# Moving the low-half weight splits of the gated-delta projection stage from the Pool engine to the Vector engine

A Trainium2 kernel in raw Bass, reviewed for correctness before it was run.

## The reference

~~~python
import jax, jax.numpy as jnp
from jax import lax
import numpy as np
import math
D_MODEL = 1024
BATCH = 1
SEQ = 512
DEPTH = 1
GRID_W = 64
Q_BLOCK = 128
ROPE_THETA = 10000.0
EPS = 1e-6
H_A = 8
QK_NOPE = 64
QK_ROPE = 32
V_DIM_A = 64
Q_LORA = 256
KV_LORA = 128
H_B = 8
KV_B = 2
HD_B = 64
D_FF = 4 * D_MODEL
PLE_DIM = 256
IN_SPLITS = [Q_LORA, KV_LORA + QK_ROPE, H_B * HD_B, KV_B * HD_B, KV_B * HD_B, D_MODEL, D_MODEL]
D_IN = sum(IN_SPLITS)
def rmsnorm(x, g):
    xf = x.astype(jnp.float32)
    y = xf * lax.rsqrt(jnp.mean(xf * xf, axis=-1, keepdims=True) + EPS)
    return (y * g.astype(jnp.float32)).astype(x.dtype)
def rope_angles(pos, dim):
    inv = ROPE_THETA ** (-jnp.arange(0, dim, 2, dtype=jnp.float32) / dim)
    return pos.astype(jnp.float32)[:, None] * inv[None, :]
def apply_rope(x, ang):
    cos = jnp.cos(ang)[None, :, None, :].astype(x.dtype)
    sin = jnp.sin(ang)[None, :, None, :].astype(x.dtype)
    x1, x2 = jnp.split(x, 2, axis=-1)
    return jnp.concatenate([x1 * cos - x2 * sin, x1 * sin + x2 * cos], axis=-1)
def blocked_attention(q, k, v):
    B, S, Hk, G, dk = q.shape
    nb = S // Q_BLOCK
    qb = q.reshape(B, nb, Q_BLOCK, Hk, G, dk).transpose(1, 0, 2, 3, 4, 5)
    def one_block(qblk):
        s = jnp.einsum("bqhgd,bkhd->bhgqk", qblk, k).astype(jnp.float32)
        pr = jax.nn.softmax(s, axis=-1).astype(v.dtype)
        return jnp.einsum("bhgqk,bkhd->bqhgd", pr, v)
    o = lax.map(one_block, qb)
    return o.transpose(1, 0, 2, 3, 4, 5).reshape(B, S, Hk * G, v.shape[-1])
def first_inputs(seed: int = 0) -> dict:
    key = jax.random.key(seed)
    ks = jax.random.split(key, 24)
    f32 = jnp.float32
    def w(k, shape, fan_in):
        return jax.random.normal(k, shape, f32) * (fan_in ** -0.5)
    def gain(k, shape):
        return 1.0 + 0.05 * jax.random.normal(k, shape, f32)
    L = DEPTH
    return {
        "x": jax.random.normal(ks[0], (BATCH, SEQ, D_MODEL), f32),
        "p": jax.random.normal(ks[1], (DEPTH, BATCH, SEQ, PLE_DIM), f32),
        "g_mix": gain(ks[2], (L, D_MODEL)),
        "w_in": w(ks[3], (L, D_MODEL, D_IN), D_MODEL),
        "g_qa": gain(ks[4], (L, Q_LORA)),
        "w_qb": w(ks[5], (L, Q_LORA, H_A * (QK_NOPE + QK_ROPE)), Q_LORA),
        "g_kva": gain(ks[6], (L, KV_LORA)),
        "w_kvb": w(ks[7], (L, KV_LORA, H_A * (QK_NOPE + V_DIM_A)), KV_LORA),
        "g_qn": gain(ks[8], (L, HD_B)),
        "g_kn": gain(ks[9], (L, HD_B)),
        "w_oa": w(ks[10], (L, H_A * V_DIM_A, D_MODEL), H_A * V_DIM_A),
        "w_ob": w(ks[11], (L, H_B * HD_B, D_MODEL), H_B * HD_B),
        "w_o": w(ks[12], (L, D_MODEL, D_MODEL), D_MODEL),
        "g_mlp": gain(ks[13], (L, D_MODEL)),
        "w_up": w(ks[14], (L, D_MODEL, D_FF), D_MODEL),
        "w_down": w(ks[15], (L, D_FF, D_MODEL), D_FF),
        "g_ple": gain(ks[16], (L, D_MODEL)),
        "w_ple_gate": w(ks[17], (L, D_MODEL, D_MODEL), D_MODEL),
        "w_ple": w(ks[18], (L, PLE_DIM, D_MODEL), PLE_DIM),
        "g_final": gain(ks[19], (D_MODEL,)),
    }
def first_block(x, p, g_mix, w_in, g_qa, w_qb, g_kva, w_kvb, g_qn, g_kn, w_oa, w_ob, w_o,
              g_mlp, w_up, w_down, g_ple, w_ple_gate, w_ple, g_final):
    B, S, D = x.shape
    ROWS = S // GRID_W
    t = jnp.arange(S)
    row = jnp.broadcast_to(jnp.arange(ROWS)[:, None], (ROWS, GRID_W)).reshape(-1)
    col = jnp.broadcast_to(jnp.arange(GRID_W)[None, :], (ROWS, GRID_W)).reshape(-1)
    ang_1d = rope_angles(t, QK_ROPE)
    ang_row = rope_angles(row, HD_B // 2)
    ang_col = rope_angles(col, HD_B // 2)
    split_idx = list(np.cumsum(IN_SPLITS)[:-1])
    scale_a = (QK_NOPE + QK_ROPE) ** -0.5
    scale_b = HD_B ** -0.5
    for i in range(DEPTH):
        h = rmsnorm(x, g_mix[i])
        z = jnp.einsum("bsd,de->bse", h, w_in[i])
        q_lat, kv_lat, qb, kb, vb, gate_a, gate_b = jnp.split(z, split_idx, axis=-1)
        cq = rmsnorm(q_lat, g_qa[i])
        qa = jnp.einsum("bsr,re->bse", cq, w_qb[i]).reshape(B, S, H_A, QK_NOPE + QK_ROPE)
        qa_nope, qa_rope = jnp.split(qa, [QK_NOPE], axis=-1)
        qa_rope = apply_rope(qa_rope, ang_1d)
        c_kv, k_pe = jnp.split(kv_lat, [KV_LORA], axis=-1)
        c_kv = rmsnorm(c_kv, g_kva[i])
        k_pe = apply_rope(k_pe[:, :, None, :], ang_1d)
        kva = jnp.einsum("bsr,re->bse", c_kv, w_kvb[i]).reshape(B, S, H_A, QK_NOPE + V_DIM_A)
        ka_nope, va = jnp.split(kva, [QK_NOPE], axis=-1)
        qa_full = (jnp.concatenate([qa_nope, qa_rope], axis=-1) * scale_a)[:, :, :, None, :]
        ka_full = jnp.concatenate([ka_nope, jnp.broadcast_to(k_pe, (B, S, H_A, QK_ROPE))], axis=-1)
        oa = blocked_attention(qa_full, ka_full, va).reshape(B, S, H_A * V_DIM_A)
        ya = jnp.einsum("bse,ed->bsd", oa, w_oa[i])
        qb = rmsnorm(qb.reshape(B, S, H_B, HD_B), g_qn[i])
        kb = rmsnorm(kb.reshape(B, S, KV_B, HD_B), g_kn[i])
        vb = vb.reshape(B, S, KV_B, HD_B)
        qr, qc = jnp.split(qb, 2, axis=-1)
        qb = jnp.concatenate([apply_rope(qr, ang_row), apply_rope(qc, ang_col)], axis=-1)
        kr, kc = jnp.split(kb, 2, axis=-1)
        kb = jnp.concatenate([apply_rope(kr, ang_row), apply_rope(kc, ang_col)], axis=-1)
        qb = (qb * scale_b).reshape(B, S, KV_B, H_B // KV_B, HD_B)
        ob = blocked_attention(qb, kb, vb).reshape(B, S, H_B * HD_B)
        yb = jnp.einsum("bse,ed->bsd", ob, w_ob[i])
        merged = jax.nn.sigmoid(gate_a) * ya + jax.nn.sigmoid(gate_b) * yb
        x = x + jnp.einsum("bsd,de->bse", merged, w_o[i])
        h2 = rmsnorm(x, g_mlp[i])
        u = jax.nn.relu(jnp.einsum("bsd,df->bsf", h2, w_up[i]))
        x = x + jnp.einsum("bsf,fd->bsd", u * u, w_down[i])
        h3 = rmsnorm(x, g_ple[i])
        gate = jax.nn.sigmoid(jnp.einsum("bsd,de->bse", h3, w_ple_gate[i]))
        x = x + gate * jnp.einsum("bsk,kd->bsd", p[i], w_ple[i])
    return rmsnorm(x, g_final)
DEPTH_2 = 2
N_A_LAYERS = DEPTH_2 // 2
N_B_LAYERS = DEPTH_2 - N_A_LAYERS
GDN_HEADS = 8
GDN_DK = 128
GDN_DV = 128
GDN_QK_WIDTH = GDN_HEADS * GDN_DK
GDN_V_WIDTH = GDN_HEADS * GDN_DV
GDN_CONV = 4
GDN_CHUNK = 64
GDN_IN_WIDTH = 2 * GDN_QK_WIDTH + 2 * GDN_V_WIDTH + 2 * GDN_HEADS
FOX_HEADS = 16
FOX_HD = 64
FOX_WIDTH = FOX_HEADS * FOX_HD
FOX_QBLOCK = 128
KV_WIDTH = 2 * FOX_WIDTH + FOX_HEADS
D_FF_2 = int(math.ceil(8 * D_MODEL / 3 / 256) * 256)
RMS_EPS = 1e-6
def rms_norm(x, w):
    xf = x.astype(jnp.float32)
    y = xf * lax.rsqrt(jnp.mean(xf * xf, axis=-1, keepdims=True) + RMS_EPS)
    return (y * w.astype(jnp.float32)).astype(x.dtype)
def l2_normalize(x):
    xf = x.astype(jnp.float32)
    return xf * lax.rsqrt(jnp.sum(xf * xf, axis=-1, keepdims=True) + RMS_EPS)
def causal_depthwise_conv_silu(x, w):
    k_width = w.shape[0]
    y = lax.conv_general_dilated(
        x, w[:, None, :].astype(x.dtype), window_strides=(1,), padding=[(k_width - 1, 0)],
        dimension_numbers=("NWC", "WIO", "NWC"), feature_group_count=x.shape[-1])
    return jax.nn.silu(y)
def gated_delta_rule_chunked(q, k, v, g, beta):
    b_sz, t_len, n_h, d_k = q.shape
    d_v = v.shape[-1]
    c = GDN_CHUNK
    n_c = t_len // c
    def to_chunks(a):
        return a.reshape(b_sz, n_c, c, n_h, *a.shape[3:]).swapaxes(2, 3)
    qc, kc, vc, gc, bc = map(to_chunks, (q, k, v, g, beta))
    G = jnp.cumsum(gc, axis=-1)
    causal = jnp.tril(jnp.ones((c, c), dtype=bool))
    strict = jnp.tril(jnp.ones((c, c), dtype=bool), -1)
    diff = G[..., :, None] - G[..., None, :]
    decay_mat = jnp.where(causal, jnp.exp(jnp.where(causal, diff, 0.0)), 0.0)
    kk = jnp.einsum("bnhcd,bnhsd->bnhcs", kc, kc)
    a_strict = jnp.where(strict, bc[..., :, None] * kk * decay_mat, 0.0)
    rhs = jnp.concatenate([bc[..., None] * kc * jnp.exp(G)[..., None], bc[..., None] * vc], axis=-1)
    sol = lax.linalg.triangular_solve(a_strict, rhs, left_side=True, lower=True, unit_diagonal=True)
    w_c, u_c = sol[..., :d_k], sol[..., d_k:]
    a_qk = jnp.einsum("bnhcd,bnhsd->bnhcs", qc, kc) * decay_mat
    g_last = G[..., -1]
    q_dec = qc * jnp.exp(G)[..., None]
    k_dec = kc * jnp.exp(g_last[..., None] - G)[..., None]
    xs = tuple(jnp.moveaxis(a, 1, 0) for a in (q_dec, k_dec, u_c, w_c, a_qk, jnp.exp(g_last)))
    def step(state, inp):
        qg, kd, u_i, w_i, a_i, gl = inp
        v_new = u_i - jnp.einsum("bhcd,bhde->bhce", w_i, state)
        o = jnp.einsum("bhcd,bhde->bhce", qg, state) + jnp.einsum("bhcs,bhse->bhce", a_i, v_new)
        state = state * gl[..., None, None] + jnp.einsum("bhcd,bhce->bhde", kd, v_new)
        return state, o
    s0 = jnp.zeros((b_sz, n_h, d_k, d_v), jnp.float32)
    _, o = lax.scan(step, s0, xs)
    return o.transpose(1, 0, 3, 2, 4).reshape(b_sz, t_len, n_h, d_v)
def gated_deltanet_mixer(h, w_in, conv_w, a_log, dt_bias, out_norm, w_out):
    b_sz, t_len, _ = h.shape
    proj = h @ w_in
    o1 = 2 * GDN_QK_WIDTH + GDN_V_WIDTH
    o2 = o1 + GDN_V_WIDTH
    qkv = causal_depthwise_conv_silu(proj[..., :o1], conv_w)
    z = proj[..., o1:o2].reshape(b_sz, t_len, GDN_HEADS, GDN_DV)
    b_logit = proj[..., o2:o2 + GDN_HEADS]
    a_in = proj[..., o2 + GDN_HEADS:]
    q = qkv[..., :GDN_QK_WIDTH].reshape(b_sz, t_len, GDN_HEADS, GDN_DK)
    k = qkv[..., GDN_QK_WIDTH:2 * GDN_QK_WIDTH].reshape(b_sz, t_len, GDN_HEADS, GDN_DK)
    v = qkv[..., 2 * GDN_QK_WIDTH:].reshape(b_sz, t_len, GDN_HEADS, GDN_DV).astype(jnp.float32)
    q = l2_normalize(q) * (GDN_DK ** -0.5)
    k = l2_normalize(k)
    beta = jax.nn.sigmoid(b_logit.astype(jnp.float32))
    g = -jnp.exp(a_log.astype(jnp.float32)) * jax.nn.softplus(
        a_in.astype(jnp.float32) + dt_bias.astype(jnp.float32))
    o = gated_delta_rule_chunked(q, k, v, g, beta).astype(h.dtype)
    o = rms_norm(o, out_norm) * jax.nn.silu(z)
    return o.reshape(b_sz, t_len, GDN_V_WIDTH) @ w_out
def shared_kv(x, kv_norm, w_kv, b_forget):
    b_sz, t_len, _ = x.shape
    kvf = rms_norm(x, kv_norm) @ w_kv
    k = kvf[..., :FOX_WIDTH].reshape(b_sz, t_len, FOX_HEADS, FOX_HD).transpose(0, 2, 1, 3)
    v = kvf[..., FOX_WIDTH:2 * FOX_WIDTH].reshape(b_sz, t_len, FOX_HEADS, FOX_HD).transpose(0, 2, 1, 3)
    f_logit = (kvf[..., 2 * FOX_WIDTH:] + b_forget).astype(jnp.float32)
    log_f_cum = jnp.cumsum(jax.nn.log_sigmoid(f_logit), axis=1).transpose(0, 2, 1)
    return k, v, log_f_cum
def forgetting_attention_mixer(h, w_q, w_o, k, v, log_f_cum):
    b_sz, t_len, _ = h.shape
    q = (h @ w_q).reshape(b_sz, t_len, FOX_HEADS, FOX_HD).transpose(0, 2, 1, 3)
    scale = FOX_HD ** -0.5
    outs = []
    for blk in range(t_len // FOX_QBLOCK):
        s0 = blk * FOX_QBLOCK
        e = s0 + FOX_QBLOCK
        s = jnp.einsum("bhqd,bhkd->bhqk", q[:, :, s0:e], k[:, :, :e]).astype(jnp.float32) * scale
        s = s + log_f_cum[:, :, s0:e, None] - log_f_cum[:, :, None, :e]
        mask = (s0 + jnp.arange(FOX_QBLOCK))[:, None] >= jnp.arange(e)[None, :]
        p = jax.nn.softmax(jnp.where(mask, s, -jnp.inf), axis=-1)
        outs.append(jnp.einsum("bhqk,bhkd->bhqd", p.astype(v.dtype), v[:, :, :e]))
    o = jnp.concatenate(outs, axis=2)
    return o.transpose(0, 2, 1, 3).reshape(b_sz, t_len, FOX_WIDTH) @ w_o
def swiglu(h, w_in, w_out):
    gu = h @ w_in
    return (jax.nn.silu(gu[..., :D_FF_2]) * gu[..., D_FF_2:]) @ w_out
def second_inputs(seed: int = 0) -> dict:
    key = jax.random.key(seed)
    ks = jax.random.split(key, 20)
    f32 = jnp.float32
    def w(k, shape, fan_in):
        return jax.random.normal(k, shape, f32) * (fan_in ** -0.5)
    def gain(k, shape):
        return 1.0 + 0.1 * jax.random.normal(k, shape, f32)
    x = jax.random.normal(ks[0], (BATCH, SEQ, D_MODEL), f32)
    a_init = jax.random.uniform(ks[9], (N_A_LAYERS, GDN_HEADS), f32, 1.0, 16.0)
    dt = jnp.exp(jax.random.uniform(ks[10], (N_A_LAYERS, GDN_HEADS), f32, math.log(1e-3), math.log(0.1)))
    return {
        "x": x,
        "pre_mix_norm": gain(ks[1], (DEPTH_2, D_MODEL)),
        "post_mix_norm": gain(ks[2], (DEPTH_2, D_MODEL)),
        "pre_ffn_norm": gain(ks[3], (DEPTH_2, D_MODEL)),
        "post_ffn_norm": gain(ks[4], (DEPTH_2, D_MODEL)),
        "w_ffn_in": w(ks[5], (DEPTH_2, D_MODEL, 2 * D_FF_2), D_MODEL),
        "w_ffn_out": w(ks[6], (DEPTH_2, D_FF_2, D_MODEL), D_FF_2),
        "gdn_w_in": w(ks[7], (N_A_LAYERS, D_MODEL, GDN_IN_WIDTH), D_MODEL),
        "gdn_conv": w(ks[8], (N_A_LAYERS, GDN_CONV, 2 * GDN_QK_WIDTH + GDN_V_WIDTH), GDN_CONV),
        "gdn_a_log": jnp.log(a_init),
        "gdn_dt_bias": dt + jnp.log(-jnp.expm1(-dt)),
        "gdn_out_norm": gain(ks[11], (N_A_LAYERS, GDN_DV)),
        "gdn_w_out": w(ks[12], (N_A_LAYERS, GDN_V_WIDTH, D_MODEL), GDN_V_WIDTH),
        "kv_norm": gain(ks[13], (D_MODEL,)),
        "w_kv": w(ks[14], (D_MODEL, KV_WIDTH), D_MODEL),
        "b_forget": 2.0 + 0.5 * jax.random.normal(ks[15], (FOX_HEADS,), f32),
        "fox_w_q": w(ks[16], (N_B_LAYERS, D_MODEL, FOX_WIDTH), D_MODEL),
        "fox_w_o": w(ks[17], (N_B_LAYERS, FOX_WIDTH, D_MODEL), FOX_WIDTH),
    }
def second_block(x, pre_mix_norm, post_mix_norm, pre_ffn_norm, post_ffn_norm, w_ffn_in, w_ffn_out,
              gdn_w_in, gdn_conv, gdn_a_log, gdn_dt_bias, gdn_out_norm, gdn_w_out,
              kv_norm, w_kv, b_forget, fox_w_q, fox_w_o):
    k_sh = v_sh = c_sh = None
    for layer in range(DEPTH_2):
        h = rms_norm(x, pre_mix_norm[layer])
        if layer < N_A_LAYERS:
            i = layer
            mix = gated_deltanet_mixer(h, gdn_w_in[i], gdn_conv[i], gdn_a_log[i], gdn_dt_bias[i],
                                       gdn_out_norm[i], gdn_w_out[i])
        else:
            i = layer - N_A_LAYERS
            if i == 0:
                k_sh, v_sh, c_sh = shared_kv(x, kv_norm, w_kv, b_forget)
            mix = forgetting_attention_mixer(h, fox_w_q[i], fox_w_o[i], k_sh, v_sh, c_sh)
        x = x + rms_norm(mix, post_mix_norm[layer])
        f = swiglu(rms_norm(x, pre_ffn_norm[layer]), w_ffn_in[layer], w_ffn_out[layer])
        x = x + rms_norm(f, post_ffn_norm[layer])
    return x
def setup_inputs(seed=0):
    out = dict(first_inputs(seed))
    for name, value in second_inputs(seed + 1).items():
        if name != "x":
            out[name + "_2"] = value
    return out
def reference(
    x, p, g_mix, w_in, g_qa, w_qb, g_kva, w_kvb, g_qn, g_kn, w_oa, w_ob, w_o, g_mlp, w_up,
    w_down, g_ple, w_ple_gate, w_ple, g_final, pre_mix_norm_2, post_mix_norm_2, pre_ffn_norm_2,
    post_ffn_norm_2, w_ffn_in_2, w_ffn_out_2, gdn_w_in_2, gdn_conv_2, gdn_a_log_2,
    gdn_dt_bias_2, gdn_out_norm_2, gdn_w_out_2, kv_norm_2, w_kv_2, b_forget_2, fox_w_q_2,
    fox_w_o_2,
):
    x = first_block(
        x, p, g_mix, w_in, g_qa, w_qb, g_kva, w_kvb, g_qn, g_kn, w_oa, w_ob, w_o, g_mlp, w_up,
        w_down, g_ple, w_ple_gate, w_ple, g_final,
    )
    return second_block(
        x, pre_mix_norm_2, post_mix_norm_2, pre_ffn_norm_2, post_ffn_norm_2, w_ffn_in_2,
        w_ffn_out_2, gdn_w_in_2, gdn_conv_2, gdn_a_log_2, gdn_dt_bias_2, gdn_out_norm_2,
        gdn_w_out_2, kv_norm_2, w_kv_2, b_forget_2, fox_w_q_2, fox_w_o_2,
    )
_drawn_inputs = setup_inputs
def setup_inputs(seed=0):
    import zlib
    import numpy as np
    out = dict(_drawn_inputs(seed))
    spreads = {}
    factors = {'g_mix': 4.895, 'g_qa': 8.0, 'g_kva': 5.612, 'g_qn': 8.0, 'g_kn': 8.0, 'g_ple': 25.83}
    for name, (base, spread) in spreads.items():
        noise = np.random.default_rng([zlib.crc32(name.encode()), seed]).standard_normal(out[name].shape)
        drawn = base * np.exp(spread * noise) if base else spread * noise
        out[name] = __import__('jax').numpy.asarray(drawn.astype(out[name].dtype))
    for name, factor in factors.items():
        out[name] = (out[name] * factor).astype(out[name].dtype)
    return out
~~~

## The kernel before

This version passed the check below.

Parts that the change does not touch are left out, as marked.

~~~python
import numpy as np
P = 128
T = 512
TT = T // P
D = 1024
DT = D // P
EPS = 1e-6
GRID_W = 64
ROPE_THETA = 10000.0
HEADS = 8
NOPE, ROPE, DV_A = 64, 32, 64
DQ_A = NOPE + ROPE
Q_LORA, KV_LORA = 256, 128
HD_B, KV_B = 64, 2
D_FF = 4 * D
COL_QLAT, COL_KV = 0, Q_LORA
COL_QB = COL_KV + KV_LORA + ROPE
COL_KB = COL_QB + HEADS * HD_B
COL_VB = COL_KB + KV_B * HD_B
COL_GATES = COL_VB + KV_B * HD_B
GH = 8
GDN_QKV = 3 * GH * P
FOX_HEADS, FOX_HD = 16, 64
D_FF2 = 2816
CHUNK = 2048
SOLVE = 32
EXPONENT_LIMIT = 40.0
NEG = -1.0e30
GAIN_ROWS = [("g_mix", 8), ("g_qa", 2), ("g_kva", 1), ("g_mlp", 8), ("g_ple", 8), ("g_final", 8),
             ("pre_mix_norm_2", 16), ("post_mix_norm_2", 16), ("pre_ffn_norm_2", 16),
             ("post_ffn_norm_2", 16), ("kv_norm_2", 8), ("gdn_out_norm_2", 1)]
GAIN_AT = {}
# ... lines 33 to 38 left out
N_GAINS = _row + 2
CONV_TAPS = 4
N_CONV = CONV_TAPS * 3 * GH
CONST_AT = {}
# ... lines 43 to 47 left out
N_CONST = _col
N_SMALL_CONST = CONST_AT["earlier"][0]
# ... lines 50 to 91 left out
class Stage:
# ... lines 93 to 95 left out
    def sem(self, name):
        s = self.stack.enter_context(self.nc.semaphore(f"{self.label}_{name}"))
        self.sems.append(s)
        return s
    def sbuf(self, name, shape, dtype):
        return self.stack.enter_context(self.nc.sbuf_tensor(f"{self.label}_{name}", shape, dtype))
# ... lines 102 to 115 left out
class Weights:
    def __init__(self, nc, enter, plan, packed):
# ... lines 118 to 121 left out
        self.raw = enter(nc.sbuf_tensor("weights_raw", [P, 2, CHUNK], f32))
        self.high = enter(nc.sbuf_tensor("weights_high", [P, 2, CHUNK], f32r))
        self.low = enter(nc.sbuf_tensor("weights_low", [P, 2, CHUNK], f32r))
        self.loaded = [enter(nc.semaphore(f"weights_loaded_{s}")) for s in range(2)]
        self.high_ready = enter(nc.semaphore("weights_high_ready"))
        self.low_ready = enter(nc.semaphore("weights_low_ready"))
        self.products = enter(nc.semaphore("products_done"))
# ... lines 129 to 272 left out
WEIGHTS = ("w_in", "w_qb", "w_kvb", "w_oa", "w_ob", "w_o", "w_up", "w_down", "w_ple", "w_ple_gate", "gdn_w_in_2",
# ... lines 274 to 276 left out
def gain_columns(inputs):
# ... lines 278 to 280 left out
    for name in ("g_qn", "g_kn"):
        out[:, GAIN_AT[name]] = np.tile(inputs[name].reshape(HD_B), 2)
    return out
def build_program(nc, w, plan, constants, tables, out):
# ... lines 285 to 288 left out
    ALU, ACT, AX = mybir.AluOpType, mybir.ActivationFunctionType, mybir.AxisListType
# ... lines 290 to 294 left out
    with ctx:
        weights = Weights(nc, enter, plan, w["weights"])
        const = enter(nc.sbuf_tensor("const", [P, N_SMALL_CONST], f32))
        gains = enter(nc.sbuf_tensor("gains", [P, N_GAINS], f32))
        conv = enter(nc.sbuf_tensor("conv", [P, N_CONV], f32))
        x = enter(nc.sbuf_tensor("x_stream", [P, DT, T], f32))
        square_sum = enter(nc.sbuf_tensor("square_sum", [P, T], f32))
        psum = enter(nc.psum_tensor("psum", [P, 8, T], f32))
# ... lines 303 to 528 left out
        def block_one(memory):
            keep_one = memory.enter_context
            gates = keep_one(nc.sbuf_tensor("gates", [P, 2 * DT, T], f32))
            split = keep_one(nc.sbuf_tensor("block1_split", [P, 2, DT, T], f32r))
            attn = ExitStack()
            with attn:
                def keep(name, shape, dtype=f32):
                    return attn.enter_context(nc.sbuf_tensor(name, shape, dtype))
# ... lines 537 to 542 left out
                k_pe = until_rope.enter_context(nc.sbuf_tensor("k_pe", [P, T], f32))
                with ExitStack() as latents:
                    q_lat = latents.enter_context(nc.sbuf_tensor("q_lat", [P, 2, T], f32))
                    kv_lat = latents.enter_context(nc.sbuf_tensor("kv_lat", [P, 1, T], f32))
# ... lines 547 to 554 left out
            with nc.sbuf_tensor("merged", [P, 2, DT, T], f32r) as merged:
# ... lines 556 to 1516 left out
                            last.then_inc(turned, 1)
                        if tokens is not None:
                            turn(0)
                            turn(1)
                        pe.wait_ge(weights.low_ready, start + 1)
                        high, low = weights.parts(Chunk(start), DT)
                        for k in range(DT):
                            if tokens is not None:
                                pe.wait_ge(low_done, k + 1)
                            for m in range(2):
                                sl = slice(m * P, (m + 1) * P)
                                last = product(psum[:, out_bank[m], :], (high[:, k, sl], low[:, k, sl]),
                                               (split[:, 0, k, :], split[:, 1, k, :]), k == 0, k == DT - 1)
                                if k == DT - 1:
                                    last.then_inc(weights.products, 1)
                            if tokens is not None and k + 2 < DT:
                                turn(k + 2)
                        for c in range(1, chunks):
                            pe.wait_ge(weights.low_ready, start + c + 1)
                            for m in range(2):
                                whole_tile(start + c, m, out_bank[2 * c + m], split)
                        closing.tensor(pe)
                    @block.scalar
                    def _(act):
                        if tokens is not None:
                            for k in range(DT):
                                act.wait_ge(turned, k + 1)
                                nc.scalar.copy(split[:, 0, k, :], psum[:, 6 + k % 2, :]).then_inc(high_ready, 1)
                        weights.split_high(act, Chunk(start + 1))
                        for c in range(chunks):
                            closing.square(act, 2 * c)
                            closing.square(act, 2 * c + 1)
                            if c + 2 <= chunks:
                                weights.split_high(act, Chunk(start + c + 2))
                        closing.scalar(act)
                    @block.vector
                    def _(dve):
                        if tokens is not None:
                            for k in range(DT):
                                dve.wait_ge(high_ready, k + 1)
                                nc.vector.tensor_tensor(out=split[:, 1, k, :], in0=psum[:, 6 + k % 2, :],
                                                        in1=split[:, 0, k, :].bitcast(f32), op=ALU.subtract).then_inc(low_done, 1)
                        weights.split_low_vector(dve, start + 1)
                        for c in range(chunks):
                            for m in (2 * c, 2 * c + 1):
                                if m >= 1:
                                    closing.accumulate(dve, m)
                            if c + 2 <= chunks:
                                weights.split_low_vector(dve, start + c + 2)
                        closing.vector(dve)
        def swiglu(label, entry, split, gain_after, last_layer):
            start = weights.start[label]
            f_tiles, down_chunks = D_FF2 // P, D_FF2 // 256
            out_bank = (6, 7, 2, 3, 4, 5, 0, 1)
            with stage(label) as s:
                entry = entry(s)
                hidden = s.sbuf("hidden", [P, 2, f_tiles, T], f32r)
                gate = s.sbuf("gate", [P, 2, T], f32)
                tanh = s.sbuf("tanh", [P, 2, T], f32)
                gated = s.sbuf("gated", [P, 2, T], f32)
                inner = s.sbuf("inner", [P, 2, T], f32)
                gate_ready, tanh_ready, gated_ready, inner_ready, high_ready, hidden_ready = [s.sem(n) for n in (
                    "gate_ready", "tanh_ready", "gated_ready", "inner_ready", "high_ready", "hidden_ready")]
                stat = entry.stat
                last_tiles = weights.tiles_before[start + f_tiles + down_chunks - 1]
                closing = Closing(s, gain_after, out_bank, last_tiles, (gate, tanh, (gated, inner), entry.factor, stat),
                                  stat[:, 3, :], last_layer)
                def bank_of(f):
                    return 2 * (f % 3)
                with nc.Block() as block:
                    @block.sync
                    def _(sp):
                        weights.load_for(sp, label)
                        closing.sync(sp)
                    @block.tensor
                    def _(pe):
                        entry.sum_squares(pe)
                        first_tiles(pe, entry, start, (0, 1))
                        entry.spread_factor(pe)
                        for f in range(1, f_tiles):
                            pe.wait_ge(weights.low_ready, start + f + 1)
                            if f >= 3:
                                pe.wait_ge(gate_ready, f - 2)
                            whole_tile(start + f, 0, bank_of(f), split)
                            if f >= 3:
                                pe.wait_ge(inner_ready, f - 2)
                            whole_tile(start + f, 1, bank_of(f) + 1, split)
                        for c in range(down_chunks):
                            pe.wait_ge(weights.low_ready, start + f_tiles + c + 1)
                            high, low = weights.parts(Chunk(start + f_tiles + c), 2)
                            pe.wait_ge(hidden_ready, 2 * c + 2)
                            for m in range(DT):
                                if c == 0:
                                    if m < 2:
                                        pe.wait_ge(entry.factor_ready, 1)
                                    else:
                                        pe.wait_ge((gate_ready, inner_ready)[m % 2], f_tiles - 3 + m // 2)
                                sl = slice(m * P, (m + 1) * P)
                                for k in range(2):
                                    last = product(psum[:, out_bank[m], :], (high[:, k, sl], low[:, k, sl]),
                                                   (hidden[:, 0, 2 * c + k, :], hidden[:, 1, 2 * c + k, :]),
                                                   c == k == 0, c == down_chunks - 1 and k == 1)
                                last.then_inc(weights.products, 1)
                        closing.tensor(pe)
                    @block.scalar
                    def _(act):
                        entry.scalar(act)
                        weights.split_high(act, Chunk(start + 1))
                        entry.copy_factor(act)
                        for f in range(f_tiles):
                            act.wait_ge(gate_ready, f + 1)
                            if f >= 2:
                                act.wait_ge(gated_ready, f - 1)
                            nc.scalar.activation(tanh[:, f % 2, :], gate[:, f % 2, :], ACT.Tanh, scale=0.5).then_inc(tanh_ready, 1)
                            act.wait_ge(inner_ready, f + 1)
                            nc.scalar.copy(hidden[:, 0, f, :], inner[:, f % 2, :]).then_inc(high_ready, 1)
                            weights.split_high(act, Chunk(start + f + 2))
                        for c in range(down_chunks - 1):
                            weights.split_high(act, Chunk(start + f_tiles + c + 2))
                        for m in range(DT):
                            closing.square(act, m)
                        closing.scalar(act)
                    @block.gpsimd
                    def _(pool):
                        closing.gpsimd(pool)
                    @block.vector
                    def _(dve):
                        entry.vector(dve)
                        dve.wait_ge(entry.mean, 1)
                        nc.vector.tensor_scalar(stat[:, 3, :], stat[:, 0, :], EPS, None, ALU.mult)
                        weights.split_low_vector(dve, start + 1)
                        dve.wait_ge(entry.factor_ready, 1)
                        for f in range(f_tiles):
                            bank = bank_of(f)
                            dve.wait_ge(weights.products, weights.tiles_before[start + f] + 1)
                            if f >= 2:
                                dve.wait_ge(tanh_ready, f - 1)
                            nc.vector.tensor_tensor(out=gate[:, f % 2, :], in0=psum[:, bank, :], in1=entry.factor[:],
                                                    op=ALU.mult).then_inc(gate_ready, 1)
                            dve.wait_ge(tanh_ready, f + 1)
                            if f >= 2:
                                dve.wait_ge(inner_ready, f - 1)
                            nc.vector.scalar_tensor_tensor(out=gated[:, f % 2, :], in0=tanh[:, f % 2, :], scalar=1.0,
                                                           in1=gate[:, f % 2, :], op0=ALU.add, op1=ALU.mult).then_inc(gated_ready, 1)
                            dve.wait_ge(weights.products, weights.tiles_before[start + f] + 2)
                            dve.wait_ge(gated_ready, f + 1)
                            if f >= 2:
                                dve.wait_ge(hidden_ready, f - 1)
                            nc.vector.scalar_tensor_tensor(out=inner[:, f % 2, :], in0=gated[:, f % 2, :], scalar=0.5,
                                                           in1=psum[:, bank + 1, :], op0=ALU.mult, op1=ALU.mult).then_inc(inner_ready, 1)
                            dve.wait_ge(high_ready, f + 1)
                            nc.vector.tensor_tensor(out=hidden[:, 1, f, :], in0=inner[:, f % 2, :],
                                                    in1=hidden[:, 0, f, :].bitcast(f32), op=ALU.subtract).then_inc(hidden_ready, 1)
                            weights.split_low_vector(dve, start + f + 2)
                        for c in range(down_chunks - 1):
                            weights.split_low_vector(dve, start + f_tiles + c + 2)
                        for m in range(1, DT):
                            closing.accumulate(dve, m)
                        closing.vector(dve)
        def copy_to(target, scale=None):
            def finish(bank, tile):
                if scale is None:
                    return nc.vector.tensor_copy(target[:, ds(tile, 1), :], psum[:, bank:bank + 1, :])
                return nc.vector.tensor_scalar(target[:, ds(tile, 1), :], psum[:, bank:bank + 1, :], scale, None, ALU.mult)
            return finish
        def gdn_project(norm, split, qkv, z2, lower, columns, scratch, kept):
            start = weights.start["gdn_in"]
            order = [GH + i for i in range(GH)] + [i for i in range(GH)] + [2 * GH + i for i in range(GH)]
            n_tiles = len(order)
            z_chunk = start + 1 + n_tiles // 2
            vector_low_from = start + 1 + n_tiles // 2 - 3
            NH = TT * GH
            to_rows, solver_rows, inverse_out, inverse_t_out, written = kept
            def chunk_of(o):
                return start + o // 2 + (1 if o >= 2 else 0)
            def tile_done(o):
                return weights.tiles_before[chunk_of(o)] + o % 2 + 1
            def gate_done(side, j):
                return weights.tiles_before[z_chunk + 2 * side + 1] + j + 1
            with stage("gdn_in") as s:
                norm = norm(s)
                mixed = s.sbuf("mixed", [P, 2, T], f32)
                tanh = s.sbuf("tanh", [P, 2, T], f32)
                squares = s.sbuf("squares", [P, 2, T], f32)
                decay = s.sbuf("decay", [P, GH, P], f32)
                grown = s.sbuf("grown", [P, 2, GH, P], f32)
                masks = s.sbuf("masks", [P, 2, P], f32)
                gate_gain = s.sbuf("gate_gain", [P, P], f32)
                head_row = s.sbuf("head_row", [P, 3, GH], f32)
                raw = s.sbuf("raw", [P, 4, TT, 2 * GH], f32)
                work = s.sbuf("work", [P, 3, NH], f32)
                rows_sb = s.sbuf("rows_sb", [NH, 2, P], f32)
                y, size, e, sp = [raw[:, n, :, :] for n in range(4)]
                log_k, log_q, g = [work[:, n, :] for n in range(3)]
                G, C, R1, R2, minus_e1, e_key, e_last, half_beta = [columns[:, n, :] for n in range(8)]
                by_head = "p (n h) -> p n h"
                (bank_free, tap_done, convolved, tanh_ready, activated, z_read, squared, square_summed, consts_in, col_dve, col_act, col_pe,
                 rows_written, diff_ready, diff_exp, kk_done, lower_ready, solver_in, made, taken, eye_in, rows_at) = [s.sem(n) for n in (
                    "bank_free", "tap_done", "convolved", "tanh_ready", "activated", "z_read", "squared", "square_summed", "consts_in",
                    "col_dve", "col_act", "col_pe", "rows_written", "diff_ready", "diff_exp", "kk_done", "lower_ready", "solver_in",
                    "made", "taken", "eye_in", "rows_at")]
                grown_in = [s.sem(f"grown_in_{n}") for n in range(2)]
                blocks_out = s.sem("blocks_out")
                M, X, step_product = [scratch[:, 2 * n:2 * n + 2, :].rearrange("p a (b c) -> p (a b) c", c=SOLVE) for n in range(3)]
                def per_chunk(m):
                    return m.rearrange(by_head, n=TT)
                with nc.Block() as block:
                    @block.sync
                    def _(sp_):
                        at = CONST_AT["earlier"][0]
                        sp_.dma_start(masks[:].rearrange("p n c -> p (n c)"), constants[:, at:at + 2 * P]).then_inc(consts_in, 16)
                        sp_.dma_start(gate_gain[:], w["gate_gain"]).then_inc(consts_in, 16)
                        sp_.dma_start(head_row[:, 0:2, :], w["head_rows"]).then_inc(consts_in, 16)
                        for n in range(start + 2, start + 10):
                            weights.load(sp_, n)
                        sp_.wait_ge(col_dve, 12)
                        sp_.dma_start(to_rows[0], rows_sb[:, 0, :]).then_inc(rows_written, 16)
                        weights.load(sp_, start + 10)
                        sp_.wait_ge(rows_written, 16)
                        for n in range(TT):
                            if n >= 2:
                                sp_.wait_ge(diff_ready, n - 1)
                            sp_.dma_start(grown[:, n % 2, :, :].rearrange("p h t -> p (h t)"),
                                          to_rows[0, n * GH:(n + 1) * GH, :].rearrange("(o h) t -> o (h t)", o=1).broadcast_to([P, GH * P])
                                          ).then_inc(grown_in[n % 2], 16)
                            if n < 2:
                                weights.load(sp_, start + 11 + n)
                        for n in range(TT):
                            sp_.wait_ge(lower_ready, 2 * n + 2)
                            for r in range(4):
                                at = slice(r * SOLVE, (r + 1) * SOLVE)
                                sp_.dma_start(solver_rows[n, r].rearrange("h s t -> s h t"), lower[at, n, :, at]).then_inc(blocks_out, 16)
                            if n == 1:
                                weights.load(sp_, start + 13)
                        at = CONST_AT["eye"][0]
                        sp_.dma_start(X.rearrange("p a b -> p (a b)"), constants[:, at:at + SOLVE * SOLVE]).then_inc(eye_in, 16)
                        sp_.wait_ge(blocks_out, 16 * 4 * TT)
                        sp_.dma_start(M.rearrange("p a b -> p (a b)"), solver_rows.rearrange("n r h s t -> (n r h) (s t)")).then_inc(solver_in, 16)
                        weights.load(sp_, start + 14)
                        weights.load(sp_, start + 15)
                        sp_.wait_ge(col_dve, 17)
                        sp_.dma_start(to_rows[1], rows_sb[:, 1, :]).then_inc(written, 16)
                        for n in range(start + 16, weights.end("gdn_in") + 2):
                            weights.load(sp_, n)
                        sp_.wait_ge(taken, SOLVE - 1)
                        sp_.dma_start(inverse_out.rearrange("n r h i c -> (n r h) (i c)"), X.rearrange("p a b -> p (a b)")).then_inc(written, 16)
                        sp_.wait_ge(made, SOLVE)
                        sp_.dma_start(inverse_t_out.rearrange("n r h c i -> (n r h) (c i)"),
                                      step_product.rearrange("p a b -> p (a b)")).then_inc(written, 16)
                    @block.tensor
                    def _(pe):
                        def sum_of_squares(i, first_col):
                            pe.wait_ge(squared, i + 1)
                            for n in range(TT):
                                at = first_col + n * GH + i % GH
                                last = nc.tensor.matmul(psum[:, 5, at:at + 1], squares[:, i % 2, n * P:(n + 1) * P], ones,
                                                        start=True, stop=True)
                            last.then_inc(square_summed, 1)
                        def key_key(n):
                            for half in range(2):
                                if n >= 1:
                                    pe.wait_ge(lower_ready, 2 * (n - 1) + half + 1)
                                for i in range(4):
                                    k = qkv[:, GH + 4 * half + i, n * P:(n + 1) * P]
                                    last = nc.tensor.matmul(psum[:, 6 + half, i * P:(i + 1) * P], k, k, start=True, stop=True)
                                last.then_inc(kk_done, 1)
                        norm.tensor(pe)
                        pe.wait_ge(weights.low_ready, start + 1)
                        high, low = weights.parts(Chunk(start), DT)
                        for k in range(DT):
                            norm.wait_tile(pe, k)
                            for m in range(2):
                                sl = slice(m * P, (m + 1) * P)
                                last = product(psum[:, m, :], (high[:, k, sl], low[:, k, sl]),
                                               (split[:, 0, k, :], split[:, 1, k, :]), k == 0, k == DT - 1)
                                if k == DT - 1:
                                    last.then_inc(weights.products, 1)
                        pe.wait_ge(weights.low_ready, start + 2)
                        high, low = weights.parts(Chunk(start + 1), DT)
                        for j in range(TT):
                            for k in range(DT):
                                token = [split[:, n, k, j * P:(j + 1) * P] for n in range(2)]
                                last = product(psum[:, 4, j * 2 * GH:(j + 1) * 2 * GH], token, (high[:, k, :], low[:, k, :]),
                                               k == 0, k == DT - 1)
                        last.then_inc(weights.products, 1)
                        for o in range(2, n_tiles):
                            if o % 2 == 0:
                                pe.wait_ge(weights.low_ready, chunk_of(o) + 1)
                            if o >= 4:
                                pe.wait_ge(bank_free, o - 3)
                            whole_tile(chunk_of(o), o % 2, o % 4, split)
                            if 2 <= o < GH + 2:
                                sum_of_squares(o - 2, 0)
                            if o == GH + 4:
                                pe.wait_ge(col_dve, 6)
                                nc.tensor.matmul(psum[:, 4, 2 * NH:3 * NH], masks[:, 0, :], g, start=True, stop=True)
                                nc.tensor.matmul(psum[:, 4, 3 * NH:4 * NH], ones.broadcast_to([P, P]), g, start=True, stop=True).then_inc(col_pe, 1)
                            if o == GH + 5:
                                pe.wait_ge(col_dve, 9)
                                nc.tensor.transpose(psum[0:NH, 5, P:2 * P], R1, identity).then_inc(col_pe, 1)
                            if GH + 6 <= o < 2 * GH + 6:
                                if o == GH + 6:
                                    pe.wait_ge(col_dve, 12)
                                sum_of_squares(GH + o - GH - 6, 2 * NH)
                            if 2 * GH + 1 <= o < 2 * GH + 1 + TT:
                                key_key(o - 2 * GH - 1)
                        pe.wait_ge(col_dve, 16)
                        nc.tensor.transpose(psum[0:NH, 5, 3 * P:4 * P], R2, identity).then_inc(col_pe, 1)
                        for side in range(2):
                            for half in range(2):
                                chunk = z_chunk + 2 * side + half
                                pe.wait_ge(weights.low_ready, chunk + 1)
                                parts = weights.parts(Chunk(chunk), 4)
                                for j in range(TT):
                                    if half == 0:
                                        if side == 0:
                                            pe.wait_ge(bank_free, n_tiles - 3 + j)
                                        else:
                                            pe.wait_ge(z_read, j + 1)
                                    for k in range(4):
                                        a = 4 * half + k
                                        token = [split[:, n, a, j * P:(j + 1) * P] for n in range(2)]
                                        last = product(psum[:, j, :], token, [p[:, k, :] for p in parts], a == 0, a == DT - 1)
                                    last.then_inc(weights.products, 1)
                    @block.scalar
                    def _(act):
                        norm.scalar(act)
                        weights.split_high(act, Chunk(start + 1))
                        for o in range(n_tiles):
                            tile = order[o]
                            act.wait_ge(weights.products, tile_done(o))
                            if o >= 2:
                                act.wait_ge(activated, o - 1)
                            nc.scalar.activation(mixed[:, o % 2, :], psum[:, o % 4, :], ACT.Copy,
                                                 scale=conv[:, tile + 3 * n_tiles:tile + 3 * n_tiles + 1]).then_inc(tap_done, 1)
                            if o % 2 and o >= 2:
                                weights.split_high(act, Chunk(chunk_of(o) + 2))
                            if o in (1, 2):
                                weights.split_high(act, Chunk(start + o + 1))
                            act.wait_ge(bank_free, o + 1)
                            nc.scalar.activation(tanh[:, o % 2, :], mixed[:, o % 2, :], ACT.Tanh, scale=0.5).then_inc(tanh_ready, 1)
# ... lines 1858 to 1882 left out
                        for side in range(2):
                            for j in range(TT):
                                o = n_tiles + TT * side + j
                                act.wait_ge(weights.products, gate_done(side, j))
                                act.wait_ge(activated, o - 1)
# ... lines 1888 to 1893 left out
                    def _(pool):
                        norm.gpsimd(pool)
                        for n in range(start + 1, vector_low_from):
                            weights.split_low(pool, Chunk(n))
                    @block.vector
                    def _(dve):
# ... lines 1900 to 1931 left out
                        def column_step(o):
# ... lines 1933 to 1976 left out
                            if o == 2 * GH + 6:
                                dve.wait_ge(square_summed, 2 * GH)
                                nc.vector.tensor_scalar(log_q, psum[:, 5, 2 * NH:3 * NH], 4.0 * EPS, None, ALU.add).then_inc(col_dve, 2)
                            if o == n_tiles - 1:
                                dve.wait_ge(col_act, 5)
                                nc.vector.scalar_tensor_tensor(out=R2, in0=log_q, scalar=-0.5, in1=G, op0=ALU.mult, op1=ALU.add).then_inc(col_dve, 2)
                        done = 0
                        for o in range(n_tiles):
                            tile = order[o]
                            dve.wait_ge(tap_done, o + 1)
                            for tap in (2, 1, 0):
                                back = 3 - tap
                                if tap < 2:
                                    dve.wait_ge(convolved, 2 * o + back - 1)
                                at = tile + tap * n_tiles
                                nc.vector.scalar_tensor_tensor(
                                    out=mixed[:, o % 2, back:T], in0=psum[:, o % 4, 0:T - back], scalar=conv[:, at:at + 1],
# ... lines 1994 to 1998 left out
                            c = chunk_of(o) + 2
                            if o % 2 and o >= 2 and c >= vector_low_from:
                                if c == vector_low_from:
                                    dve.wait_ge(weights.low_ready, vector_low_from)
                                weights.split_low_vector(dve, c)
                        for side in range(2):
                            for j in range(TT):
                                o = n_tiles + TT * side + j
                                dve.wait_ge(tanh_ready, o + 1)
                                dve.wait_ge(activated, o - 1)
# ... lines 2009 to 2031 left out
        def gdn_chain(qkv, z2, lower, columns, kept):
            NH = TT * GH
# ... lines 2034 to 2482 left out
        def fox_rows(f_raw, minus_c, minus_c_in):
            with stage("fox_rows") as s:
# ... lines 2485 to 2488 left out
                kept = nc.dram_tensor("minus_c_rows", (FOX_HEADS, T), f32, kind="Internal").ap()
# ... lines 2490 to 2517 left out
        def block_two():
            with ExitStack() as gdn:
                def keep(name, shape, dtype=f32):
                    return gdn.enter_context(nc.sbuf_tensor(name, shape, dtype))
# ... lines 2522 to 2525 left out
                kept = [nc.dram_tensor(name, shape, f32, kind="Internal").ap() for name, shape in (
                    ("gdn_rows", (2, TT * GH, P)), ("gdn_blocks", (TT, 4, GH, SOLVE, SOLVE)),
                    ("gdn_inverse", (TT, 4, GH, SOLVE, SOLVE)), ("gdn_inverse_t", (TT, 4, GH, SOLVE, SOLVE)))]
                kept.append(gdn.enter_context(nc.semaphore("gdn_kept_written")))
                with nc.sbuf_tensor("gdn_scratch", [P, 6, T], f32) as scratch, nc.sbuf_tensor("gdn_split", [P, 2, DT, T], f32r) as split:
# ... lines 2531 to 2533 left out
                with nc.sbuf_tensor("gdn_out_split", [P, 2, DT, T], f32r) as split:
                    project_and_add("gdn_out", split, lambda t: gain("post_mix_norm_2", t), tokens=z2)
            def feed_forward(layer):
                with nc.sbuf_tensor(f"ffn_split{layer}", [P, 2, DT, T], f32r) as split:
# ... lines 2538 to 2540 left out
            with ExitStack() as fox:
                def keep_fox(name, shape, dtype=f32):
                    return fox.enter_context(nc.sbuf_tensor(name, shape, dtype))
# ... lines 2544 to 2548 left out
                minus_c_in = fox.enter_context(nc.semaphore("minus_c_loaded"))
                with nc.sbuf_tensor("fox_f_raw", [FOX_HEADS, T], f32) as f_raw:
# ... lines 2551 to 2561 left out
def kernel(**inputs):
# ... lines 2563 to 2568 left out
    laid_out = {
# ... lines 2570 to 2574 left out
        "head_rows": np.tile(np.stack([inputs["gdn_a_log_2"][0], inputs["gdn_dt_bias_2"][0]])[None], (P, 1, 1)),
        "gate_gain": np.tile(inputs["gdn_out_norm_2"].reshape(1, P), (P, 1)),
# ... lines 2577 to 2579 left out
    for name, value in laid_out.items():
        a = np.ascontiguousarray(value)
        arrays[f"in_{name}"] = a
        handles[name] = nc.dram_tensor(f"in_{name}", a.shape, mybir.dt.from_np(a.dtype), kind="ExternalInput").ap()
    arrays["shape_constants"] = shape_constants()
    arrays["rope_tables"] = rope_tables()
    constants = nc.dram_tensor("shape_constants", (P, N_CONST), mybir.dt.float32, kind="ExternalInput").ap()
    tables = nc.dram_tensor("rope_tables", (4, P, T), mybir.dt.float32, kind="ExternalInput").ap()
    out = nc.dram_tensor("out", (P, DT, T), mybir.dt.float32, kind="ExternalOutput").ap()
# ... lines 2589 to 2593 left out
~~~

## The change

Each weight chunk is split into a high part on the Scalar engine and a low remainder, so that the matrix products keep more precision. In the `gdn_in` stage the low remainder was made by Pool for the early chunks and by Vector for the late ones, with `vector_low_from` marking the handover. The change moves that mark to `start + 2`, so Pool makes only the first low part and Vector takes the rest inside its tile loop. The aim is to take the slower engine off the path that feeds the tensor engine.

~~~diff
--- before.py
+++ after.py
@@ -1683,9 +1683,9 @@
             start = weights.start["gdn_in"]
             order = [GH + i for i in range(GH)] + [i for i in range(GH)] + [2 * GH + i for i in range(GH)]
             n_tiles = len(order)
             z_chunk = start + 1 + n_tiles // 2
-            vector_low_from = start + 1 + n_tiles // 2 - 3
+            vector_low_from = start + 2
             NH = TT * GH
             to_rows, solver_rows, inverse_out, inverse_t_out, written = kept
             def chunk_of(o):
                 return start + o // 2 + (1 if o >= 2 else 0)
~~~

## The check

The check is the build for the chip, then a run in the instruction-level simulator with its race detector on. The run must end, and the outputs must be finite and agree with the reference within bounds. The ways it can end:

A. it passes
B. a data race: two accesses to the same memory (SBUF, PSUM or DRAM) that nothing orders, a PSUM bank conflict among them
C. a semaphore race: a wait that different increments can meet, or an increment or clear that is not ordered with a wait and can change what the wait sees
D. deadlock or hang: instructions wait on each other for ever, whether the build finds the cycle, the simulator stops, or the run times out
E. NaN or inf turns up in an output or on the way
F. wrong values: finite, but they differ from the reference by more than the check allows
G. a read of memory that was never written or still holds another tile's data, or an access out of bounds
H. the build refuses the kernel: no space, an operand or instruction that the hardware rules do not allow, or a check of the builder such as low-precision accumulation
I. the chip stops the program with an error

## The review, before the run

The change moves one boundary. The main question is whether each chunk still has exactly one engine that makes its low part, in the order the `low_ready` counter assumes.

**Numbers.** `n_tiles` is 24. `chunk_of(o)` gives `start` for tiles 0 and 1, `start+2` for tiles 2 and 3, `start+3` for 4 and 5, and so on up to `start+12`. Chunk `start+1` holds the narrow beta/decay columns, and `z_chunk` is `start+13`. `vector_low_from` was `start+10` and is now `start+2`.

**Producers of `low_ready`.** Everywhere in the kernel, chunk `n` is ready when the counter reaches `n + 1`. The neighbouring stages show that each stage splits from `start + 1` on, so this one begins at `start + 1`.
- Pool runs `for n in range(start + 1, vector_low_from)`. Before, that was `start+1` to `start+9`. Now it is `start+1` alone, which leaves the counter at `start+2`.
- Vector splits `c = chunk_of(o) + 2` under `if o % 2 and o >= 2 and c >= vector_low_from`. The first such `o` is 3, where `c = start+2+2 = start+4`. Tile 5 gives `start+5`, and so on.
- Chunks `start+2` and `start+3` therefore have no producer. Scalar has a special case for them, `if o in (1, 2): weights.split_high(act, Chunk(start + o + 1))`. The Vector loop shows no counterpart.

**Could a left-out line fill the gap?** The five lines before `c = chunk_of(o) + 2` must close the tap instruction, wait for tanh, form the activated tile and run the column step. That leaves no room for a split. An unconditional split of `start+2` there or in the Vector prologue would have duplicated Pool's work in the version that passed.

**Tracing the engines.**
- PE finishes tiles 0 and 1 on chunk `start`, then the narrow product after `pe.wait_ge(weights.low_ready, start + 2)`, which Pool satisfies. At `o = 2` it waits for `chunk_of(2) + 1 = start+3`. The counter stands at `start+2`.
- Scalar completes tiles 0 and 1, makes the high part of `start+2`, and at `o = 2` waits for `weights.products` to reach `tile_done(2)`. PE never gives that increment.
- Vector completes tiles 0 and 1 and at `o = 2` stops at `dve.wait_ge(tap_done, 3)`. Scalar increments `tap_done` only after that product. Vector's first split comes after tile 3, so it is never reached.
- Pool has left its loop. Sync eventually blocks too, at the latest on `col_dve`, whose steps depend on later tiles.

PE waits for a low part that no instruction makes, while Scalar and Vector wait for PE. This does not depend on timing.

**Handover wait.** `if c == vector_low_from` can no longer hold, because `c` starts at `start+4`. The explicit wait between Pool's last increment and Vector's first is lost. Here Vector stops before its first split anyway.

**Checked and found safe.**
- Buffers: shapes, dtypes, SBUF sizes and PSUM banks are untouched, so the build has nothing new to refuse.
- Pool's split of `start+1` and its order against the previous stage are unchanged.
- `bank_free`, `convolved` and `activated` keep their old counts, and tiles 0 and 1 use banks 0 and 1 as before.
- Upper end: Vector at `o = 23` still gives `start+14`, so the z chunks continue as before.
- Numerics: no stale low part is read, because PE's wait holds it back.

A mark of `start + 4` would match the loop: Pool makes `start+1` to `start+3`, and at `o = 3` the handover wait fires.

Least trust: the condition on `c` in the Vector tile loop, whose first value does not follow the moved mark.

Chances: A 3%, B 1%, C 2%, D 91%, E 0.5%, F 1%, G 1%, H 0.3%, I 0.2%.

Forecast: D.

## The result

The version deadlocked.

~~~text
DeadlockException: Deadlock detected!
simulate(): machine quiescent with 47 timeline(s) still parked — deadlock:
  core 0 I-6771: parked on SemWait { wait: SyncWait { sync_type: semaphore, id: 103, ant_name: Some("weights_low_ready"), wait_mode: sem_ge_imm, wait_value: Some(63), wait_reg: None }, receive_overhead_ns: 0 }
  core 0 I-7004: parked on DeviceAcquire { device: Engine { engine: PE, component: WAIT_STAGE }, role: OTHER, parts: DeviceParts { mask: 65535, mode: 0 } }
  core 0 I-7004: parked on SemWait { wait: SyncWait { sync_type: semaphore, id: 103, ant_name: Some("weights_low_ready"), wait_mode: sem_ge_imm, wait_value: Some(63), wait_reg: None }, receive_overhead_ns: 29 }
  core 0 I-7005: parked on DeviceAcquire { device: Engine { engine: PE, component: WAIT_STAGE }, role: OTHER, parts: DeviceParts { mask: 65535, mode: 0 } }
  core 0 I-7006: parked on DeviceAcquire { device: Engine { engine: PE, component: WAIT_STAGE }, role: OTHER, parts: DeviceParts { mask: 65535, mode: 0 } }
  core 0 I-7007: parked on DeviceAcquire { device: Engine { engine: PE, component: WAIT_STAGE }, role: OTHER, parts: DeviceParts { mask: 65535, mode: 0 } }
  core 0 I-7008: parked on DeviceAcquire { device: Engine { engine: PE, component: WAIT_STAGE }, role: OTHER, parts: DeviceParts { mask: 65535, mode: 0 } }
  core 0 I-7009: parked on DeviceAcquire { device: Engine { engine: PE, component: WAIT_STAGE }, role: OTHER, parts: DeviceParts { mask: 65535, mode: 0 } }
  core 0 I-7010: parked on DeviceAcquire { device: Engine { engine: PE, component: WAIT_STAGE }, role: OTHER, parts: DeviceParts { mask: 65535, mode: 0 } }
  core 0 I-7011: parked on DeviceAcquire { device: Engine { engine: PE, component: WAIT_STAGE }, role: OTHER, parts: DeviceParts { mask: 65535, mode: 0 } }
  core 0 I-7019: parked on DeviceAcquire { device: Engine { engine: PE, component: WAIT_STAGE }, role: OTHER, parts: DevicePar
~~~

## The repair

A later version passed the same check. Against the failing version:

~~~diff
--- before.py
+++ after.py
@@ -1678,19 +1678,19 @@
                 if scale is None:
                     return nc.vector.tensor_copy(target[:, ds(tile, 1), :], psum[:, bank:bank + 1, :])
                 return nc.vector.tensor_scalar(target[:, ds(tile, 1), :], psum[:, bank:bank + 1, :], scale, None, ALU.mult)
             return finish
         def gdn_project(norm, split, qkv, z2, lower, columns, scratch, kept):
             start = weights.start["gdn_in"]
             order = [GH + i for i in range(GH)] + [i for i in range(GH)] + [2 * GH + i for i in range(GH)]
             n_tiles = len(order)
             z_chunk = start + 1 + n_tiles // 2
-            vector_low_from = start + 2
+            vector_low_from = start + 4
             NH = TT * GH
             to_rows, solver_rows, inverse_out, inverse_t_out, written = kept
             def chunk_of(o):
                 return start + o // 2 + (1 if o >= 2 else 0)
             def tile_done(o):
                 return weights.tiles_before[chunk_of(o)] + o % 2 + 1
             def gate_done(side, j):
                 return weights.tiles_before[z_chunk + 2 * side + 1] + j + 1
             with stage("gdn_in") as s:
~~~

## Why

**The fault.** The change sets `vector_low_from = start + 2`. Two loops share that mark, and together they must cover every chunk from `start + 1` to `start + 14`.

- Pool runs `for n in range(start + 1, vector_low_from)`, so it now makes only the low part of `start + 1`.
- Vector splits `c = chunk_of(o) + 2` under `if o % 2 and o >= 2 and c >= vector_low_from`. With `chunk_of(o)` as `start + o // 2 + (1 if o >= 2 else 0)`, the first odd tile from 2 on is `o = 3`. There `c` is `start + 2 + 2`, which is `start + 4`.

Chunks `start + 2` and `start + 3` are made by neither. Scalar covers their high parts on tiles 1 and 2 through `if o in (1, 2): weights.split_high(act, Chunk(start + o + 1))`. The printed Vector loop has no matching case.

**Code order on each engine.**

1. On PE, the narrow product after `pe.wait_ge(weights.low_ready, start + 2)` follows tiles 0 and 1. Pool's single split raises the counter to `start + 2`, so that wait passes. Next comes tile `o = 2`, which starts with `pe.wait_ge(weights.low_ready, chunk_of(o) + 1)`, a wait for `start + 3`.
2. On Pool, nothing remains in the shown loop after `start + 1`.
3. On Scalar, trip `o = 2` opens with `act.wait_ge(weights.products, tile_done(o))`, before its `tap_done` increment. PE gives that product only after the wait in item 1.
4. On Vector, trip `o = 2` opens with `dve.wait_ge(tap_done, o + 1)`. The loop's first printed split stands at the end of trip `o = 3`, so it lies behind this wait.

PE waits for an increment whose proper producers no longer exist. The next increment in the printed code, Vector's split of `start + 4`, sits behind Scalar, which waits for PE. The counter stays at `start + 2`.

**The message.** The tool shows I-7004, which is parked on the PE wait stage, also parked on `weights_low_ready` with `wait_value: Some(63)`. Read as `start + 3`, this gives `start` = 60. A count from the reference sizes agrees. Packed into chunks of 2048 columns per partition, the first block's weights take 13 chunks for `w_in` and 47 for the rest. The packing code itself is left out, so this agreement supports the reading without proving it.

**The repair.** One line differs: `vector_low_from = start + 4`. Pool's range becomes `start + 1` to `start + 3`, and Vector's first `c` equals the mark at `o = 3`. Every chunk from `start + 1` to `start + 14` again has one producer in the printed loops. The inner condition `if c == vector_low_from` is true again as well, so Vector waits for `low_ready` to reach `start + 4`, meaning all three Pool splits are done, before it adds its own. This restores the missing work, so it cures the fault. The repaired version passed the check.

**Not settled.** The list of parked timelines is cut off, so the Scalar and Vector waits above are read from the code and do not appear in the print. I-6771 waits for the same value, but its engine is not named. Sync reusing a slot of the two-slot `weights_raw` could produce such a wait, since `load(start + 4)` would need the low part of `start + 2`, but `Weights.load` is left out.

## On a chip

The hang should occur on a chip too, because PE waits on a semaphore value that no reachable instruction supplies, whatever the timing. The Trainium skill's page "Debugging Trainium Hangs" lists unsatisfiable semaphore waits among the usual causes of kernel hangs, and there the execute would end in a timeout. This rests on that page and the code; no chip run is shown.

## The review in hindsight

The forecast was right, and so was the mechanism. The deciding step was to compute the first Vector chunk instead of trusting the mark: "The first such `o` is 3, where `c = start+2+2 = start+4`." Setting that beside Pool's range left `start+2` and `start+3` with no producer. Tracing PE then gave the wait for `start+3` that fits the tool's value of 63. The review also named `start + 4` as the value that matches the loop, which is the repair that passed.

One step was weaker than it sounded. "That leaves no room for a split" guessed the contents of five lines that were not printed. The companion argument, that an unconditional split would have duplicated Pool's work, is sound. It does not exclude a split elsewhere in the left-out lines that depends on `vector_low_from`. The printed special case on Scalar made a counterpart worth looking for, and the run shows that none filled the gap.

## What to carry to other kernels

When a boundary divides work between two engines, list the items each side really produces under the new value and check that together they cover every item once. A guard such as `c >= mark` does not make the loop begin at the mark; work out the first value the loop can reach. Then check that any equality test on the mark, such as a handover wait, still becomes true on some trip. If the consumer waits on a running count, walk that count up to the first wait that no earlier increment meets.
